# A change to a kernel

A Trainium2 kernel in raw Bass. Each change is traced through the code before it is run; then its result is given, and at the end why.

## The inputs

From the reference program:

~~~python
D_MODEL = 1024
BATCH = 1
SEQ = 256
DEPTH = 2
DEC_BATCH = 8
DEC_SEQ = 8
PAST_LEN = 2048
PAGE_SIZE = 128
MIX_WIDTH = D_MODEL
GLA_HEADS = 4
GLA_WIDTH = MIX_WIDTH // 2
GLA_DV = GLA_WIDTH // GLA_HEADS
GLA_DK = GLA_DV // 2
GLA_KW = GLA_HEADS * GLA_DK
GLA_RANK = 16
GLA_GATE_NORM = 16.0
GDN_HEADS = 4
GDN_WIDTH = MIX_WIDTH - GLA_WIDTH
GDN_DK = GDN_WIDTH // GDN_HEADS
GDN_DV = GDN_DK
CONV_W = 4
CHUNK = 64
PEER_HEADS = 8
PEER_QDIM = 256
PEER_HALF = PEER_QDIM // 2
N_KEYS = 128
N_EXPERTS = N_KEYS * N_KEYS
PEER_TOPK = 16
PEER_BLOCK = 256
PLE_DIM = 256
EPS = 1e-6
SPLIT_SIZES = (GLA_KW, GLA_KW, GLA_WIDTH, GLA_WIDTH, GLA_RANK, 3 * GDN_WIDTH, GDN_WIDTH, GDN_HEADS, GDN_HEADS)
IN_WIDTH = sum(SPLIT_SIZES)
kernel_name = 'hybrid_gla_gdn_peer_step'
~~~

The reference program's inputs, by name, type and shape:

~~~text
x_prompt: float32 [1, 256, 1024]
x_sample: float32 [8, 8, 1024]
state_gla: float32 [2, 8, 4, 64, 128]
state_gdn: float32 [2, 8, 4, 128, 128]
state_conv: float32 [2, 8, 3, 1536]
p_prompt: float32 [2, 1, 256, 256]
p_sample: float32 [2, 8, 8, 256]
norm_mix: float32 [2, 1024]
w_in: float32 [2, 1024, 3608]
w_gla_up: float32 [2, 16, 256]
b_gla_gate: float32 [2, 256]
gla_norm: float32 [2, 128]
conv_w: float32 [2, 4, 1536]
gdn_a_log: float32 [2, 4]
gdn_dt_bias: float32 [2, 4]
gdn_norm: float32 [2, 128]
w_out: float32 [2, 1024, 1024]
norm_ffn: float32 [2, 1024]
w_peer_q: float32 [2, 1024, 2048]
peer_sub_keys: float32 [2, 8, 2, 128, 128]
peer_u: float32 [2, 16384, 1024]
peer_v: float32 [2, 16384, 1024]
norm_ple: float32 [2, 1024]
w_ple_gate: float32 [2, 1024, 1024]
b_ple_gate: float32 [2, 1024]
w_ple_proj: float32 [2, 256, 1024]
norm_final: float32 [1024]
~~~

## The kernel

This version passes the check below. Parts that the changes do not touch are left out, as marked.

~~~python
from contextlib import ExitStack
import concourse.bass as bass
from concourse import mybir
F32 = mybir.dt.float32
U32 = mybir.dt.uint32
ALU = mybir.AluOpType
ACT = mybir.ActivationFunctionType
AX = mybir.AxisListType.X
P = 128
EPS = 1e-6
GATE_NORM = 16.0
LOWEST = -3.0e38
TILES = 3
# ... lines 14 to 16 left out
TOPK = 16
G = 8
WCOLS = 256
RING = 4
BANK = 512
def hybrid_trunk(nc, x_prompt, x_sample, state_gla, state_gdn, state_conv, p_prompt, p_sample,
# ... lines 23 to 26 left out
    DEPTH, NB, HG, DK, DV = state_gla.shape
    HD = state_gdn.shape[2]
    SEQ, D = x_prompt.shape[1:]
    TS = x_sample.shape[1]
    NSAMP = NB * TS
    NT = SEQ + NSAMP
    KD = D // P
    NEXP = peer_u.shape[1]
    HP, NK = peer_sub_keys.shape[1], peer_sub_keys.shape[3]
    PLE = p_prompt.shape[3]
    KP = PLE // P
# ... lines 38 to 49 left out
    STEPS = [HP, HP, HP // 2]
    NSTEP = sum(STEPS)
# ... lines 52 to 57 left out
    B_OUT, B_PQ = 14, 14 + D // WCOLS
    B_PLE = B_PQ + w_peer_q.shape[2] // WCOLS
    ctx = ExitStack()
    with ctx:
# ... lines 62 to 64 left out
        xn = sb("xn", [P, TILES, D])
        aT = sb("aT", [P, KD, TILES * P])
        wring = sb("wring", [P, RING, KD, WCOLS])
        par_rows = sb("par_rows", [P, P])
        par = sb("par", [P, 76])
        PAR_MIX, PAR_FFN, PAR_PLE, PAR_CONV, PAR_GLA, PAR_GDN, PAR_BG = 0, 8, 16, 24, 72, 73, 74
        gain_row = sb("gain_row", [P, D])
        bias_row = sb("bias_row", [1, D])
        pT = sb("pT", [P, KP, TILES * P])
        ident = sb("ident", [P, P])
        twin = sb("twin", [P, P])
# ... lines 76 to 88 left out
        ssq = sb("ssq", [P, 4])
        rstd = sb("rstd", [P, 4])
# ... lines 91 to 120 left out
        def view(off, *dims, rows=P):
            n = 1
            for d in dims:
                n *= d
            assert off + n <= ARENA, (off, dims)
            v = arena[0:rows, off:off + n]
            if len(dims) == 2:
                v = v.rearrange("p (a b) -> p a b", b=dims[1])
            elif len(dims) == 3:
                v = v.rearrange("p (a b c) -> p a b c", b=dims[1], c=dims[2])
            return v
# ... lines 132 to 149 left out
        Z = 21024
# ... lines 151 to 164 left out
        def slot(n, rows=P):
            flat = view(Z + 512 * n, 512) if n < 16 else xflat[:, 512 * (n - 16):512 * (n - 15)]
# ... lines 167 to 169 left out
        def temp(i, which, rows=P):
            return view(14624 + 1024 * i + 512 * which, NH, P, rows=rows)
        def vnew(i, rows=P):
# ... lines 173 to 178 left out
        dvm = [view(Z + 512 * (0, 2, 7, 9)[hd], NB, P, rows=64) for hd in range(NH)]
        def squares(which, i):
            off = Z + 4224 + 512 * i if which == 0 else Z + 512 * (14 + i)
            if which == 1 and i == 2:
                return xflat[:, 0:NH * ROWS[2]]
            return view(off, NH * ROWS[i])
# ... lines 185 to 196 stand in the diff
        onehot = view(24576, 2, TOPK, TOPK)
        cand = view(25088, TOPK, TOPK)
# ... lines 199 to 206 stand in the diff
            behind[HP + 1 + m_] = [(0, m_)]
        behind[NSTEP - 1] = [(2, None)] + [(2, m_) for m_ in range(4)]
        ps = ctx.enter_context(nc.psum_tensor("ps", [P, 8, BANK], F32))
        def bank(n, rows=P, cols=BANK):
            return ps[0:rows, n, 0:cols]
        def heads(n, rows=P, cols=P):
            return ps[0:rows, n, 0:NH * P].rearrange("p (a b) -> p a b", b=P)[:, :, 0:cols]
# ... lines 214 to 229 left out
        rows_loaded = lsem("rows_loaded")
# ... lines 231 to 233 left out
        block_used = lsem("block_used")
# ... lines 235 to 238 left out
        sq_done = lsem("sq_done")
        var_ready = lsem("var_ready")
        std_ready = lsem("std_ready")
        xn_ready = lsem("xn_ready")
        xT_done = lsem("xT_done")
        aT_ready = lsem("aT_ready")
# ... lines 245 to 319 left out
        ds_mm = lsem("ds_mm")
        ds_add = lsem("ds_add")
        stored = [lsem(f"stored_{n}") for n in ("gla_p", "gla_s", "conv_p", "conv_s", "gdn_p", "gdn_s")]
        mix_mm = lsem("mix_mm")
        mix_add = lsem("mix_add")
        q_mm = lsem("q_mm")
        q_out = lsem("q_out")
        key_T = lsem("key_T")
        key_out = lsem("key_out")
        score_mm = lsem("score_mm")
        score_out = lsem("score_out")
# ... lines 331 to 334 left out
        v_loaded = [lsem(f"v_loaded{r}") for r in range(G)]
        u_free = lsem("u_free")
        v_free = lsem("v_free")
# ... lines 338 to 340 left out
        diag_ready = lsem("diag_ready")
# ... lines 342 to 353 left out
            def after(self, ins):
                self.n += 1
                ins.then_inc(self.own, 1)
            def settle(self):
                self.eng.wait_ge(self.own, self.n)
# ... lines 359 to 372 left out
        def _(sp):
# ... lines 374 to 376 left out
            with sp.Fori(0, DEPTH) as layer:
# ... lines 378 to 414 left out
                sp.dma_start(gain_row[:, :], row(norm_ffn, layer).to_broadcast([P, D])
                             ).then_inc(rows_loaded, 16)
                sp.dma_start(bias_row[:, :], row(b_ple_gate, layer)).then_inc(rows_loaded, 16)
                for n in range(RING, B_PQ + RING):
                    load_block(n)
                sp.wait_ge(mix_add, 12)
# ... lines 421 to 426 left out
                sp.sem_inc(met, 1)
                sp.sem_clear(range(first, last + 1))
                sp.drain().then_inc(cleared, 1)
            sp.dma_start(gain_row[:, :], norm_final.rearrange("(o d) -> o d", o=1).to_broadcast([P, D])
                         ).then_inc(rows_loaded, 16)
            sp.wait_ge(xn_ready, 3)
# ... lines 433 to 438 left out
        def _(pool):
# ... lines 440 to 474 left out
            pool.sem_inc(const_ready, 1)
            with pool.Fori(0, DEPTH) as layer:
# ... lines 477 to 495 left out
                pool.dma_start(gla_p[bass.ds(layer, 1), 0, :, :, :].rearrange(
                    "o (r s) k v -> (s k) (o r) v", s=2), gS[:, :, :]).then_inc(stored[0], 16)
# ... lines 498 to 500 left out
                ).then_inc(stored[1], 16)
                pool.wait_ge(conv_rows_ready, 1)
                pool.dma_start(conv_p[bass.ds(layer, 1), 0, :, :].rearrange("o j c -> (o j) c"),
                               conv_rows[0:3, :]).then_inc(stored[2], 16)
                pool.dma_start(conv_s[bass.ds(layer, 1), :, :, :].rearrange("o b j c -> (o b j) c"),
                               conv_rows[3:27, :]).then_inc(stored[3], 16)
# ... lines 507 to 534 left out
                pool.dma_start(gdn_p[bass.ds(layer, 1), 0, :, :, :].rearrange(
                    "o g k v -> k (o g) v"), dS[:, :, :]).then_inc(stored[4], 16)
                pool.wait_ge(ds_add, 8)
                pool.dma_start(gdn_s[bass.ds(layer, 1), :, :, :, :].rearrange(
                    "o b g k v -> k (o b g) v"), dSs.rearrange("p b g v -> p (b g) v")
                ).then_inc(stored[5], 16)
                for done in stored:
                    pool.wait_ge(done, 16)
# ... lines 543 to 549 stand in the diff
                    for par_ in range(2):
                        step = pair * 2 + par_
                        pool.wait_ge(idx_ready, step + 1)
                        for half in range(2):
                            done = step * TOPK + half * G
                            for r in range(G):
                                at = idx_u[:, par_, half * G + r:half * G + r + 1]
                                pool.wait_ge(u_free, done + r + 1)
                                pool.sem_inc(gathers, 1)
                                pool.indirect_dma_start(
                                    urow[:, r, :], None, u_l,
                                    bass.IndirectOffsetOnAxis(ap=at, axis=0)).then_inc(u_loaded[r], 16)
                            for r in range(G):
                                at = idx_u[:, par_, half * G + r:half * G + r + 1]
                                pool.wait_ge(v_free, done + r + 1)
                                pool.sem_inc(gathers, 1)
                                pool.indirect_dma_start(
                                    vrow[:, r, :], None, v_l,
                                    bass.IndirectOffsetOnAxis(ap=at, axis=0)).then_inc(v_loaded[r], 16)
                with pool.Fori(0, NSTEP // 2) as pair:
                    gather_pair(pair)
                pool.wait_ge(u_free, G + NSTEP * TOPK)
                pool.wait_ge(v_free, G + NSTEP * TOPK)
# ... lines 573 to 587 left out
        def solve_tiles(k):
            return (0, 1, 2) if k < INNER else (0, 1)
        def evacuations(upto, who):
# ... lines 591 to 611 stand in the diff
                act.wait_ge(go_mm if which == 0 else do_mm, n + 1)
                if which == 0:
                    act.wait_ge(att_ready, 3)
                act.activation(squares(which, i).rearrange("p (a b) -> p a b", b=R),
                               heads(3 + i, P, R), ACT.Square).then_inc(on_sq, 1)
            def out_log(which, n):
                i = ORDER[which][n]
                act.wait_ge(on_sum, TILES * which + n + 1)
                act.activation(squares(which, i), bank(SUM_BANK[which][n], cols=NH * ROWS[i]), ACT.Ln,
                               bias=eps[:, 0:1], scale=1.0 / P).then_inc(on_ln, 1)
            def out_inverse(which, n):
                act.wait_ge(on_ln, TILES * which + n + 1)
                v = squares(which, ORDER[which][n])
                act.activation(v, v, ACT.Exp, scale=-0.5).then_inc(on_inv, 1)
# ... lines 626 to 634 left out
            with act.Fori(0, DEPTH) as layer:
                own = Steps(act, act_step)
                act.wait_ge(first_T, 2)
# ... lines 638 to 644 stand in the diff
                for n, (name, f, blk) in enumerate(units):
                    b = 2 + n % 4
                    act.wait_ge(unit_mm, n + 1)
                    if name == "lr":
                        ins = act.activation(lrT[:, :], ps[0:RANK, b, 0:NT], ACT.Copy)
# ... lines 650 to 715 left out
                for m in range(5):
                    c = slice(512 * m, 512 * (m + 1))
                    act.activation(l2sq[:, c], qkvc[:, 0:2 * NH, :].rearrange("p a b -> p (a b)")[:, c],
                                   ACT.Square).then_inc(l2_sq, 1)
# ... lines 720 to 724 left out
                for s_ in range(2):
                    v = l2sq[:, NH * NT * s_:NH * NT * (s_ + 1)]
                    act.activation(v, v, ACT.Exp, scale=-0.5).then_inc(l2_inv, 1)
# ... lines 728 to 740 left out
                for i in range(TILES):
                    R = ROWS[i]
                    act.wait_ge(dargs, i + 1)
                    act.activation(temp(i, 0, R)[:, :, 0:R], temp(i, 0, R)[:, :, 0:R], ACT.Exp,
                                   scale=-1.0)
# ... lines 746 to 758 left out
                for k, (to, _, _, who) in enumerate(solve):
                    for i in solve_tiles(k):
                        n += 1
                        if who == "act":
                            R = ROWS[i]
                            act.wait_ge(solve_mm, n)
                            act.activation(slot(to[i], R)[:, :, 0:R], heads(i + 3 * (k % 2), R, R),
                                           ACT.Copy).then_inc(solve_act, 1)
                for i in range(2):
                    act.wait_ge(y_mm, i + 1)
                    act.activation(temp(i, 0), heads(1), ACT.Copy).then_inc(y_out, 1)
                    if i == 0:
                        for done in stored[2:4]:
                            act.wait_ge(done, 16)
                        act.wait_ge(vs_mm, 1)
                        act.activation(vnew(2, 64), heads(7, 64), ACT.Copy).then_inc(vs_ready, 1)
# ... lines 775 to 777 left out
                    act.activation(vnew(i), heads(2), ACT.Copy).then_inc(vn_ready, 1)
# ... lines 779 to 782 left out
                out_inverse(1, 0)
                out_inverse(1, 1)
# ... lines 785 to 811 stand in the diff
                    act.wait_ge(u_free, done + 2 * G)
                    act.activation(gelu[:, par_, c], hid[:, par_, c], ACT.Gelu
                                   ).then_inc(gelu_ready, 1)
                    act.wait_ge(wgt_ready, step * 2 + half + 1)
                    for r in range(G):
                        act.wait_ge(v_free, done + r + 1)
# ... lines 818 to 833 stand in the diff
                                aT[:, k, P * i:P * (i + 1)],
                                ps[:, 6 + k // 4, P * (k % 4):P * (k % 4 + 1)], ACT.Copy,
                                scale=par[:, g0:g0 + 1])
                        ins.then_inc(aT_ready, 1)
                        return
                    n = 4 * i + m
                    act.wait_ge(ple_mm, n + 1)
                    if n >= 2:
# ... lines 842 to 861 stand in the diff
                               accum_out=ssq[:, i:i + 1]).then_inc(sq_done, 1)
            act.wait_ge(var_ready, 1)
# ... lines 864 to 886 stand in the diff
                return t.unsqueeze(2).to_broadcast([R, NH, n])
            def out_norm(which, own):
                gain = par[:, PAR_GLA + which:PAR_GLA + which + 1]
                for n, i in enumerate(ORDER[which]):
# ... lines 891 to 900 left out
                        ins = dve.scalar_tensor_tensor(o4[:, :, NT:NT + R], v3, gain, silu,
                                                       ALU.mult, ALU.mult)
# ... lines 903 to 910 stand in the diff
                own.settle()
                for c in range(2):
                    own.after(dve.match_replace(s_cut[:, c, :], top[:, c, 0:8], s_cur[:, c, :],
                                                LOWEST))
                    own.after(dve.max_index(topi[:, c, 0:8], top[:, c, 0:8], s_cur[:, c, :]))
# ... lines 916 to 953 left out
                own.after(dve.tensor_reduce(pick[:, :, :], onehot[:, :, :, :], AX, ALU.add))
                own.settle()
                own.after(dve.scalar_tensor_tensor(idx_f[:, :], pick[:, 0, :], float(NK),
                                                   pick[:, 1, :], ALU.mult, ALU.add))
                dve.wait_ge(gate_exp, step + 1)
# ... lines 959 to 965 stand in the diff
            def dots(step, par_, half, tile):
                for r in range(G):
                    dve.wait_ge(u_loaded[r], (step * 2 + half + 1) * 16)
                    k = half * G + r
                    dve.tensor_tensor_reduce(
                        out=urow[:, r, :], in0=urow[:, r, :], in1=xn[:, tile, :], scale=1.0,
                        scalar=0.0, op0=ALU.mult, op1=ALU.add,
                        accum_out=hid[:, par_, k:k + 1]).then_inc(u_free, 1)
                dve.wait_ge(gelu_ready, step * 2 + half + 1)
                c = slice(half * G, half * G + G)
                dve.tensor_tensor(wgt[:, par_, c], gelu[:, par_, c], gate[:, par_, c], ALU.mult
                                  ).then_inc(wgt_ready, 1)
            def embed(i, m, own):
                if m is None:
                    dve.wait_ge(v_free, G + TOPK * sum(STEPS[:i + 1]))
# ... lines 981 to 992 stand in the diff
                n = 4 * i + m
                t, g_ = h[:, i, WCOLS * m:WCOLS * (m + 1)], sig[:, n % 2, :]
                dve.wait_ge(ple_sig, n + 1)
# ... lines 996 to 1011 stand in the diff
                dve.wait_ge(first_T, 1)
                dve.tensor_copy(par[:, :], ps[:, 7, 0:76]).then_inc(par_ready, 1)
                dve.wait_ge(first_T, 3)
                hv = halo[:, :, :].rearrange("p f (b t) -> p f b t", b=NB)
                for f in range(NC3):
# ... lines 1017 to 1023 stand in the diff
                                            ad[:, 1, :].unsqueeze(1).to_broadcast([P, TILES, HD]),
                                            ALU.add))
                own.settle()
                dve.sem_inc(y_in, 1)
# ... lines 1028 to 1055 left out
                scale = float(DK) ** -0.5
# ... lines 1057 to 1068 left out
                for f in range(NC3):
# ... lines 1070 to 1086 left out
                    dve.sem_inc(conv_done, 1)
                dve.tensor_copy(tail[:, :, 3:27].rearrange("p f (b j) -> p f b j", b=NB),
                                hv[:, :, :, TS:TS + 3])
                dve.tensor_copy(tail[:, :, 0:3], raw[:, :, SEQ - 3:SEQ]).then_inc(tail_ready, 1)
                dve.wait_ge(tail_ready, 1)
                dve.wait_ge(unit_mm, len(units))
                flat = "p a b -> p (a b)"
# ... lines 1094 to 1107 left out
                for c in range(SEQ // GLA_CHUNK):
                    dve.wait_ge(gU_mm, c + 1)
                    at = GLA_CHUNK * (c + 1) - 1
                    for r in range(2):
                        for s_ in range(2):
                            rows = slice(64 * s_, 64 * s_ + 64)
# ... lines 1114 to 1129 left out
                dve.sem_inc(qk_ready, 1)
                dve.wait_ge(gs_decayed, 1)
                gs4 = gSs[:, :, :].rearrange("p (b r) v -> p b r v", r=2)
                for n in range(8):
                    hd, half = n // 2, n % 2
                    rows = slice(64 * (hd % 2), 64 * (hd % 2) + 64)
                    s_ = gs4[rows, 4 * half:4 * half + 4, hd // 2, :]
                    dve.wait_ge(gs_mm, n + 1)
                    dve.tensor_tensor(s_, s_, ps[rows, n % 3, :].rearrange("p (b v) -> p b v", b=4),
                                      ALU.add).then_inc(gs_add, 1)
                out_norm(0, own)
                for i in range(TILES):
                    R = ROWS[i]
                    dve.wait_ge(bB_mm, i + 1)
                    for hd in range(NH):
                        src, b_row = heads(i, R, R)[:, hd, :], gst[0:R, i, hd:hd + 1]
# ... lines 1146 to 1150 left out
                for done in stored[0:4]:
                    dve.wait_ge(done, 16)
                for i in range(TILES):
# ... lines 1154 to 1172 left out
                    dve.sem_inc(P1_ready, 1)
# ... lines 1174 to 1191 left out
                def r_of(i, k_S, done):
# ... lines 1193 to 1199 left out
                    dve.tensor_tensor(r_, r_, per_head(beta[0:R, i, :], R), ALU.mult
                                      ).then_inc(done, 1)
# ... lines 1202 to 1204 left out
                for k, (to, _, _, who) in enumerate(solve):
                    for i in solve_tiles(k):
                        n += 1
                        R = ROWS[i]
                        src, t = heads(i + 3 * (k % 2), R, R), slot(to[i], R)[:, :, 0:R]
# ... lines 1210 to 1216 left out
                        if who == "+":
                            dve.tensor_tensor(t, src, t, ALU.add).then_inc(solve_dve, 1)
                        else:
                            dve.tensor_copy(t, src).then_inc(solve_dve, 1)
# ... lines 1221 to 1236 left out
                for n in range(12):
                    if n < 8:
                        hd, half = n // 2, n % 2
                        s_ = dSs[:, 4 * half:4 * half + 4, hd, :]
                        dve.wait_ge(ds_mm, n + 1)
                        dve.tensor_tensor(s_, s_, bank(n % 3).rearrange("p (b v) -> p b v", b=4),
                                          ALU.add).then_inc(ds_add, 1)
                    i, m = OUT_ORDER[n // 4], n % 4
                    t = h[:, i, WCOLS * m:WCOLS * (m + 1)]
# ... lines 1246 to 1263 stand in the diff
            dve.tensor_scalar(ssq[:, 0:3], ssq[:, 0:3], 1.0 / D, EPS, ALU.mult, ALU.add
                              ).then_inc(var_ready, 1)
            dve.wait_ge(std_ready, 1)
            dve.wait_ge(rows_loaded, 16)
            dve.reciprocal(rstd[:, 0:3], rstd[:, 0:3]).then_inc(dve_step, 1)
            dve.wait_ge(dve_step, 1)
            for i in range(TILES):
                dve.scalar_tensor_tensor(xn[:, i, :], h[:, i, :], rstd[:, i:i + 1], gain_row[:, :],
                                         ALU.mult, ALU.mult).then_inc(xn_ready, 1)
        @block.tensor
# ... lines 1274 to 1290 stand in the diff
                for k in range(KD):
                    ins = mm(out, wring[:, n % RING, k, c:c + cols], moving(k), k == 0, k == KD - 1)
                return ins
            def out_sum(which, n):
                i = ORDER[which][n]
                pe.wait_ge(on_sq, TILES * which + n + 1)
                before = SUM_BANK[which][:n]
                if SUM_BANK[which][n] in before:
                    pe.wait_ge(on_ln, TILES * which + before.index(SUM_BANK[which][n]) + 1)
# ... lines 1300 to 1302 left out
            with pe.Fori(0, DEPTH) as layer:
                pe.wait_ge(par_loaded, 7 * 16)
                pe.transpose(ps[:, 7, 0:76], par_rows[0:76, :], ident[0:76, 0:76]).then_inc(first_T, 1)
                pe.wait_ge(ptok_loaded, 48)
                for k in range(KP):
                    for i in range(TILES):
                        ins = pe.transpose(ps[:, 5 + k, P * i:P * (i + 1)],
                                           ptok[:, i, P * k:P * (k + 1)], ident[:, :])
                ins.then_inc(first_T, 1)
                pe.wait_ge(hist_loaded, 16)
                for f in range(NC3):
# ... lines 1314 to 1320 stand in the diff
                for n, (name, f, blk) in enumerate(units):
                    b = 2 + n % 4
                    if n >= 4:
                        pe.wait_ge(unit_out, n - 3)
                    if blk is not None:
# ... lines 1326 to 1346 left out
                    if blk is not None and (n + 1 == len(units) or units[n + 1][2] != blk):
                        pe.wait_ge(unit_mm, n + 1)
                        pe.sem_inc(block_used, 1)
# ... lines 1350 to 1426 left out
                for n in range(8):
                    hd, half = n // 2, n % 2
# ... lines 1429 to 1434 left out
                    mm(bank(n % 3), k_tok[0:64, 2, P * (hd // 2):P * (hd // 2 + 1)],
                       vmask[:, hd, 4 * half:4 * half + 4, :]).then_inc(gs_mm, 1)
# ... lines 1437 to 1569 left out
                def sample_states(n):
                    hd, half = n // 2, n % 2
                    if n >= 3:
                        pe.wait_ge(ds_add, n - 2)
                    mm(bank(n % 3), kd[0:64, 2, P * hd:P * (hd + 1)],
                       dvm[hd][:, 4 * half:4 * half + 4, :]).then_inc(ds_mm, 1)
# ... lines 1576 to 1578 left out
                for n in range(12):
# ... lines 1580 to 1590 left out
                    else:
                        pe.wait_ge(mix_add, n - 3)
                    for k in range(KD):
                        ins = mm(bank(MIX_BANK[m], cols=WCOLS), oall[:, k, P * i:P * (i + 1)],
                                 wring[:, (B_OUT + m) % RING, k, :], k == 0, k == KD - 1)
                    ins.then_inc(mix_mm, 1)
                    if n >= 8:
                        pe.wait_ge(mix_mm, n + 1)
# ... lines 1599 to 1664 stand in the diff
                    for k in range(KD):
                        mm(ps[:, b, 0:WCOLS], aT[:, k, P * i:P * (i + 1)],
                           wring[:, blk % RING, k, :], k == 0, False)
                    mm(ps[:, b, 0:WCOLS], ones[0:1, :], bias_row[:, WCOLS * m:WCOLS * (m + 1)],
                       False, True)
                    for k in range(KP):
# ... lines 1671 to 1689 stand in the diff
_INS = ["x_prompt", "x_sample", "state_gla", "state_gdn", "state_conv", "p_prompt", "p_sample",
        "norm_mix", "w_in", "w_gla_up", "b_gla_gate", "gla_norm", "conv_w", "gdn_a_log",
# ... lines 1692 to 1721 left out
~~~

## The check

Each version is built for the chip and then run in the instruction-level simulator with its race detector on. The run must end, and the outputs must be finite and agree with the reference within bounds. A version can fail by a data race, a semaphore race, a deadlock, NaN or inf, wrong values, a read of memory that it has not written, or a refusal by the build. The simulator fills memory that was never written with NaN and refuses most reads of bytes that still belong to an earlier tile.

## Change 1, to the kernel above

~~~diff
--- before.py
+++ after.py
@@ -185,12 +185,13 @@
         ORDER = [(0, 1, 2), (0, 2, 1)]
         SUM_BANK = [(6, 7, 6), (7, 7, 6)]
         MIX_BANK = (3, 7, 6, 5)
+        XT_BANK = [(0, 1), (2, 4), (0, 1)]
         OUT_ORDER = ORDER[1]
         oall = aT
         urow = view(0, G, D)
         vrow = view(G * D, G, D)
         keys_n = view(0, 2 * HP, P)
-        qT = view(G * D, 2 * HP, TILES * P)
+        qT = view(26112, 2, TILES * P)
         scores = view(16384, NSTEP, 2, NK)
         keysT = view(21504, 2 * HP, NK)
         diag = view(23552, G, P)
@@ -199,8 +200,9 @@
         cand2 = view(25344, TOPK * TOPK)
         s_cur = view(25600, 2, NK)
         s_cut = view(25856, 2, NK)
-        w_proj = view(26624, KP, D)
+        w_proj = view(26880, KP, D)
         sig = view(26112, 2, WCOLS)
+        AHEAD = 2
         behind = {HP: [(0, None)], 2 * HP: [(1, None)],
                   2 * HP + 1: [(1, 0), (1, 1)], 2 * HP + 2: [(1, 2), (1, 3)]}
         for m_ in range(4):
@@ -543,7 +545,7 @@
                 pool.wait_ge(mix_add, 12)
                 pool.dma_start(keys_n[:, :, :], peer_sub_keys[bass.ds(layer, 1), :, :, :, :].rearrange(
                     "o g c n d -> n (o g c) d")).then_inc(keys_loaded, 16)
-                pool.wait_ge(score_out, 12)
+                pool.wait_ge(key_T, 4)
                 u_l = peer_u.rearrange("l e d -> (l e) d")
                 v_l = peer_v.rearrange("l e d -> (l e) d")
                 def gather_pair(pair):
@@ -591,21 +593,17 @@
             return sum(len(solve_tiles(k)) for k in range(upto) if (solve[k][3] == "act") == (who == "act"))
         @block.scalar
         def _(act):
-            def norm(use, own):
+            def norm(own):
                 for i in range(TILES):
                     act.activation(xn[:, i, :], h[:, i, :], ACT.Square,
                                    accum_out=ssq[:, i:i + 1]).then_inc(sq_done, 1)
-                act.wait_ge(var_ready, use + 1)
+                act.wait_ge(var_ready, 1)
                 act.activation(rstd[:, 0:3], ssq[:, 0:3], ACT.Sqrt).then_inc(std_ready, 1)
                 for k in range(KD):
-                    act.wait_ge(xT_done, KD * use + k + 1)
-                    src = ps[:, k % 2, 0:TILES * P]
-                    if use == 1:
-                        ins = act.activation(aT[:, k, :], src, ACT.Copy)
-                    else:
-                        g0 = (PAR_MIX if use == 0 else PAR_PLE) + k
-                        ins = act.activation(aT[:, k, :], src, ACT.Copy, scale=par[:, g0:g0 + 1])
-                    ins.then_inc(aT_ready, 1)
+                    act.wait_ge(xT_done, k + 1)
+                    g0 = PAR_MIX + k
+                    act.activation(aT[:, k, :], ps[:, k % 2, 0:TILES * P], ACT.Copy,
+                                   scale=par[:, g0:g0 + 1]).then_inc(aT_ready, 1)
             def out_square(which, n):
                 i = ORDER[which][n]
                 R = ROWS[i]
@@ -638,7 +636,7 @@
                 act.activation(pT[:, 0, :], ps[:, 5, 0:TILES * P], ACT.Copy)
                 act.activation(pT[:, 1, :], ps[:, 6, 0:TILES * P], ACT.Copy).then_inc(pT_ready, 1)
                 act.wait_ge(par_ready, 1)
-                norm(0, own)
+                norm(own)
                 def conv_silu(f):
                     act.wait_ge(conv_done, f + 1)
                     act.activation(qkvc[:, f, :], qkvc[:, f, :], ACT.Silu).then_inc(qkv_act, 1)
@@ -785,27 +783,42 @@
                 out_square(1, 2)
                 out_log(1, 2)
                 out_inverse(1, 2)
-                act.wait_ge(mix_add, 12)
-                norm(1, own)
-                for done in stored[4:6]:
-                    act.wait_ge(done, 16)
-                for n in range(2 * HP):
-                    act.wait_ge(q_mm, n + 1)
-                    src = ps[:, 2 + n % 4, :]
-                    act.activation(qT[:, n, 0:NT], src[:, 0:NT], ACT.Copy)
-                    act.activation(qT[:, n, NT:], src[:, SEQ:NT], ACT.Copy).then_inc(q_out, 1)
-                for n in range(12):
-                    i, m = n // 4, n % 4
-                    act.wait_ge(score_mm, n + 1)
-                    r0, r1, s0 = 0, P, HP * i + 2 * m
-                    if i == 2:
-                        r0, r1, s0 = (0, 64, 16 + 2 * m) if m < 2 else (64, P, 16 + 2 * (m - 2))
-                    act.activation(scores[r0:r1, s0:s0 + 2, :, :].rearrange("p a b c -> p (a b c)"),
-                                   ps[r0:r1, (6 + n % 4) % 8, :], ACT.Copy).then_inc(score_out, 1)
+                for n, i in enumerate(OUT_ORDER):
+                    act.wait_ge(mix_add, 4 * (n + 1))
+                    act.activation(xn[:, i, :], h[:, i, :], ACT.Square,
+                                   accum_out=ssq[:, i:i + 1]).then_inc(sq_done, 1)
+                    act.wait_ge(var_ready, n + 2)
+                    act.activation(rstd[:, i:i + 1], ssq[:, i:i + 1], ACT.Sqrt
+                                   ).then_inc(std_ready, 1)
+                    act.wait_ge(xT_done, KD + n + 1)
+                    for b in range(2):
+                        ins = act.activation(aT[:, 4 * b:4 * b + 4, P * i:P * (i + 1)],
+                                             heads(XT_BANK[n][b]), ACT.Copy)
+                    ins.then_inc(aT_ready, 1)
                 def softmax(step):
                     act.wait_ge(cv_ready, step + 1)
                     act.activation(gexp[:, :], cv[:, :], ACT.Exp, bias=ncv[:, 0:1],
                                    accum_out=esum[:, 0:1]).then_inc(gate_exp, 1)
+                def queries(hd):
+                    for c in range(2):
+                        act.wait_ge(q_mm, 2 * hd + c + 1)
+                        act.activation(qT[:, c, 0:NT], ps[:, 6 + c, 0:NT], ACT.Copy)
+                        act.activation(qT[:, c, NT:], ps[:, 6 + c, SEQ:NT], ACT.Copy
+                                       ).then_inc(q_out, 1)
+                def score(hd):
+                    flat = "p a b c -> p (a b c)"
+                    act.wait_ge(score_mm, hd + 1)
+                    for i in range(2):
+                        act.activation(scores[:, HP * i + hd:HP * i + hd + 1, :, :].rearrange(flat),
+                                       ps[:, 6, 2 * NK * i:2 * NK * (i + 1)], ACT.Copy)
+                    rows, s0 = slice(64 * (hd // 4), 64 * (hd // 4) + 64), 2 * HP + hd % 4
+                    act.activation(scores[rows, s0:s0 + 1, :, :].rearrange(flat),
+                                   ps[rows, 7, 0:2 * NK], ACT.Copy).then_inc(score_out, 1)
+                for hd in range(AHEAD):
+                    queries(hd)
+                    score(hd)
+                    if hd == 0:
+                        softmax(0)
                 def weights(step, par_, half, unit):
                     c = slice(half * G, half * G + G)
                     done = step * TOPK + half * G
@@ -818,16 +831,15 @@
                         k = half * G + r
                         act.activation(diag[:, r, :], unit[:, :], ACT.Copy,
                                        scale=wgt[:, par_, k:k + 1]).then_inc(diag_ready, 1)
-                softmax(0)
                 def embed(i, m):
                     if m is None:
                         act.wait_ge(h_added, i + 1)
                         act.activation(xn[:, i, :], h[:, i, :], ACT.Square,
                                        accum_out=ssq[:, i:i + 1]).then_inc(sq_done, 1)
-                        act.wait_ge(var_ready, 2 + i + 1)
+                        act.wait_ge(var_ready, 4 + i + 1)
                         act.activation(rstd[:, i:i + 1], ssq[:, i:i + 1], ACT.Sqrt
                                        ).then_inc(std_ready, 1)
-                        act.wait_ge(xT_done, 2 * KD + i + 1)
+                        act.wait_ge(xT_done, KD + 3 + i + 1)
                         for k in range(KD):
                             g0 = PAR_PLE + k
                             ins = act.activation(
@@ -842,20 +854,18 @@
                         act.wait_ge(ple_done, n - 1)
                     act.activation(sig[:, n % 2, :], ps[:, 6 + n % 2, 0:WCOLS], ACT.Sigmoid
                                    ).then_inc(ple_sig, 1)
-                def pair_of(pair, unit):
-                    for par_ in range(2):
-                        step = pair * 2 + par_
-                        weights(step, par_, 0, unit)
-                        if not (isinstance(step, int) and step == NSTEP - 1):
-                            softmax(step + 1)
-                        weights(step, par_, 1, unit)
-                        if isinstance(step, int):
-                            for i, m in behind.get(step, ()):
-                                embed(i, m)
-                with act.Fori(0, HP // 2) as pair:
-                    pair_of(pair, ident)
-                for pair in range(HP // 2, NSTEP // 2):
-                    pair_of(pair, ident if pair < HP else twin)
+                for step in range(NSTEP):
+                    unit = ident if step < 2 * HP else twin
+                    weights(step, step % 2, 0, unit)
+                    if step < NSTEP - 1:
+                        softmax(step + 1)
+                    if step + AHEAD < HP:
+                        queries(step + AHEAD)
+                    weights(step, step % 2, 1, unit)
+                    if step + AHEAD < HP:
+                        score(step + AHEAD)
+                    for i, m in behind.get(step, ()):
+                        embed(i, m)
                 meet(act, layer)
             for i in range(TILES):
                 act.activation(xn[:, i, :], h[:, i, :], ACT.Square,
@@ -864,23 +874,23 @@
             act.activation(rstd[:, 0:3], ssq[:, 0:3], ACT.Sqrt).then_inc(std_ready, 1)
         @block.vector
         def _(dve):
-            def norm(use, own):
-                dve.wait_ge(sq_done, TILES * (use + 1))
+            def norm(own):
+                dve.wait_ge(sq_done, TILES)
                 dve.tensor_scalar(ssq[:, 0:3], ssq[:, 0:3], 1.0 / D, EPS, ALU.mult, ALU.add
                                   ).then_inc(var_ready, 1)
-                dve.wait_ge(std_ready, use + 1)
+                dve.wait_ge(std_ready, 1)
                 own.after(dve.reciprocal(rstd[:, 0:3], rstd[:, 0:3]))
                 own.settle()
-                if use == 1:
-                    dve.wait_ge(rows_loaded, 32)
-                for i in range(TILES):
-                    if use == 1:
-                        ins = dve.scalar_tensor_tensor(xn[:, i, :], h[:, i, :], rstd[:, i:i + 1],
-                                                       gain_row[:, :], ALU.mult, ALU.mult)
-                    else:
-                        ins = dve.tensor_scalar(xn[:, i, :], h[:, i, :], rstd[:, i:i + 1], None,
-                                                ALU.mult)
-                    ins.then_inc(xn_ready, 1)
+                for i in range(TILES):
+                    dve.tensor_scalar(xn[:, i, :], h[:, i, :], rstd[:, i:i + 1], None, ALU.mult
+                                      ).then_inc(xn_ready, 1)
+            def tile_rstd(i, before, own):
+                dve.wait_ge(sq_done, before + 3)
+                dve.tensor_scalar(ssq[:, i:i + 1], ssq[:, i:i + 1], 1.0 / D, EPS, ALU.mult,
+                                  ALU.add).then_inc(var_ready, 1)
+                dve.wait_ge(std_ready, before + 1)
+                own.after(dve.reciprocal(rstd[:, i:i + 1], rstd[:, i:i + 1]))
+                own.settle()
             def over_heads(t, R):
                 return t[0:R, 0:R].unsqueeze(1).to_broadcast([R, NH, R])
             def per_head(t, R, n=P):
@@ -903,8 +913,7 @@
                     ins.then_inc(o_ready, 1)
             def pick_experts(step, par_):
                 own = Steps(dve, pick_step)
-                own.after(dve.tensor_copy(s_cur[:, :, :], scores[:, bass.ds(step, 1), :, :]
-                                          .rearrange("p o c n -> p (o c) n")))
+                own.after(dve.tensor_copy(s_cur[:, :, :], scores[:, step, :, :]))
                 own.settle()
                 for c in range(2):
                     own.after(dve.max(top[:, c, 0:8], s_cur[:, c, :]))
@@ -959,7 +968,8 @@
                 own.after(dve.reciprocal(esum[:, 1:2], esum[:, 0:1]))
                 own.settle()
                 dve.tensor_scalar(gate[:, par_, :], gexp[:, :], esum[:, 1:2], None, ALU.mult)
-                dve.wait_ge(v_free, step * TOPK - TOPK + G if not isinstance(step, int) else G)
+                if step > 0:
+                    dve.wait_ge(v_free, step * TOPK - TOPK + G)
                 dve.tensor_scalar(idx_u[:, par_, :], idx_f[:, :], table_base[:, 0:1], None,
                                   ALU.add).then_inc(idx_ready, 1)
                 dve.sem_clear(pick_step)
@@ -981,12 +991,7 @@
                     dve.tensor_tensor(h[:, i, :], h[:, i, :],
                                       ps[:, 2 * i:2 * i + 2, :].rearrange("p a b -> p (a b)"),
                                       ALU.add).then_inc(h_added, 1)
-                    dve.wait_ge(sq_done, 2 * TILES + i + 1)
-                    dve.tensor_scalar(ssq[:, i:i + 1], ssq[:, i:i + 1], 1.0 / D, EPS, ALU.mult,
-                                      ALU.add).then_inc(var_ready, 1)
-                    dve.wait_ge(std_ready, 2 + i + 1)
-                    own.after(dve.reciprocal(rstd[:, i:i + 1], rstd[:, i:i + 1]))
-                    own.settle()
+                    tile_rstd(i, TILES + i + 1, own)
                     dve.tensor_scalar(xn[:, i, :], h[:, i, :], rstd[:, i:i + 1], None, ALU.mult
                                       ).then_inc(xn_ready, 1)
                     return
@@ -996,16 +1001,6 @@
                 own.after(dve.tensor_tensor(g_, g_, ps[:, 6 + n % 2, WCOLS:2 * WCOLS], ALU.mult))
                 own.settle()
                 dve.tensor_tensor(t, t, g_, ALU.add).then_inc(ple_done, 1)
-            def pair_of(pair, tile, own):
-                for par_ in range(2):
-                    step = pair * 2 + par_
-                    dots(step, par_, 0, tile)
-                    if not (isinstance(step, int) and step == NSTEP - 1):
-                        pick_experts(step + 1, 1 - par_)
-                    dots(step, par_, 1, tile)
-                    if isinstance(step, int):
-                        for i, m in behind.get(step, ()):
-                            embed(i, m, own)
             dve.wait_ge(const_ready, 1)
             with dve.Fori(0, DEPTH) as layer:
                 own = Steps(dve, dve_step)
@@ -1017,7 +1012,7 @@
                     ins = dve.tensor_copy(hv[:, f, :, 0:CONV_W - 1], ps[:, 4, 24 * f:24 * (f + 1)]
                                           .rearrange("p (b j) -> p b j", b=NB))
                 ins.then_inc(hist_ready, 1)
-                norm(0, own)
+                norm(own)
                 dve.wait_ge(small_loaded, 80)
                 dve.wait_ge(unit_out, 2)
                 own.after(dve.tensor_tensor(ypos[:, :, :], ba[:, :, HD:2 * HD],
@@ -1246,18 +1241,29 @@
                     dve.wait_ge(mix_mm, n + 1)
                     dve.tensor_tensor(t, t, bank(MIX_BANK[m], cols=WCOLS), ALU.add
                                       ).then_inc(mix_add, 1)
-                norm(1, own)
+                    if m == 3:
+                        tile_rstd(i, n // 4 + 1, own)
+                        if n == 3:
+                            dve.wait_ge(rows_loaded, 32)
+                        dve.scalar_tensor_tensor(xn[:, i, :], h[:, i, :], rstd[:, i:i + 1],
+                                                 gain_row[:, :], ALU.mult, ALU.mult
+                                                 ).then_inc(xn_ready, 1)
                 for n in range(4):
                     dve.wait_ge(key_T, n + 1)
                     dve.tensor_copy(keysT[:, 4 * n:4 * n + 4, :].rearrange("p a b -> p (a b)"),
-                                    bank(6 + n % 2)).then_inc(key_out, 1)
+                                    bank(4 + n % 2)).then_inc(key_out, 1)
                 dve.sem_inc(u_free, G)
-                dve.wait_ge(score_out, 12)
+                dve.wait_ge(score_out, 1)
                 pick_experts(0, 0)
-                with dve.Fori(0, HP // 2) as pair:
-                    pair_of(pair, 0, own)
-                for pair in range(HP // 2, NSTEP // 2):
-                    pair_of(pair, 1 if pair < HP else 2, own)
+                for step in range(NSTEP):
+                    tile = step // HP
+                    dots(step, step % 2, 0, tile)
+                    if step + 1 < NSTEP:
+                        dve.wait_ge(score_out, min(step + 2, HP))
+                        pick_experts(step + 1, (step + 1) % 2)
+                    dots(step, step % 2, 1, tile)
+                    for i, m in behind.get(step, ()):
+                        embed(i, m, own)
                 dve.tensor_scalar(table_base[:, :], table_base[:, :], float(NEXP), None, ALU.add)
                 meet(dve, layer)
             dve.wait_ge(sq_done, 3)
@@ -1274,17 +1280,21 @@
         def _(pe):
             def mm(out, lhsT, rhs, start=True, stop=True):
                 return pe.matmul(out, lhsT, rhs, start=start, stop=stop, skip_group_check=True)
-            def transpose_rows(use):
-                pe.wait_ge(xn_ready, TILES * (use + 1))
+            def transpose_rows():
+                pe.wait_ge(xn_ready, TILES)
                 for k in range(KD):
-                    n = KD * use + k
                     if k >= 2:
-                        pe.wait_ge(aT_ready, n - 1)
+                        pe.wait_ge(aT_ready, k - 1)
                     for i in range(TILES):
                         ins = pe.transpose(ps[:, k % 2, P * i:P * (i + 1)],
                                            xn[:, i, P * k:P * (k + 1)], ident[:, :])
                     ins.then_inc(xT_done, 1)
-                pe.wait_ge(aT_ready, KD * (use + 1))
+                pe.wait_ge(aT_ready, KD)
+            def transpose_tile(i, banks):
+                for k in range(KD):
+                    ins = pe.transpose(heads(banks[k // 4])[:, k % 4, :],
+                                       xn[:, i, P * k:P * (k + 1)], ident[:, :])
+                ins.then_inc(xT_done, 1)
             def arrived(n):
                 pe.wait_ge(w_loaded[n % RING], 16 * (n // RING + 1))
             def product(out, n, c, cols, moving):
@@ -1314,7 +1324,7 @@
                     ins = pe.transpose(ps[:, 4, 24 * f:24 * (f + 1)], hist_rows[:, P * f:P * (f + 1)],
                                        ident[0:24, 0:24])
                 ins.then_inc(first_T, 1)
-                transpose_rows(0)
+                transpose_rows()
                 pe.wait_ge(small_loaded, 80)
                 pe.wait_ge(hist_ready, 1)
                 pe.wait_ge(pT_ready, 1)
@@ -1599,66 +1609,67 @@
                         pe.sem_inc(block_used, 1)
                     if n < 5:
                         sample_states(n + 3)
-                transpose_rows(1)
-                for n in range(2 * HP):
-                    blk = B_PQ + n // 2
-                    arrived(blk)
-                    if n >= 4:
-                        pe.wait_ge(q_out, n - 3)
-                    product(ps[:, 2 + n % 4, 0:NT], blk, P * (n % 2), P, lambda k: aT[:, k, 0:NT]
-                            ).then_inc(q_mm, 1)
-                    if n % 2:
-                        pe.wait_ge(q_mm, n + 1)
-                        pe.sem_inc(block_used, 1)
+                    if n == 6:
+                        pe.wait_ge(ds_add, 7)
+                        pe.wait_ge(xn_ready, TILES + 1)
+                        transpose_tile(OUT_ORDER[0], XT_BANK[0])
+                    if n == 10:
+                        pe.wait_ge(ds_add, 8)
+                        pe.wait_ge(xn_ready, TILES + 2)
+                        transpose_tile(OUT_ORDER[1], XT_BANK[1])
+                pe.wait_ge(xn_ready, TILES + 3)
+                pe.wait_ge(aT_ready, KD + 1)
+                transpose_tile(OUT_ORDER[2], XT_BANK[2])
                 pe.wait_ge(keys_loaded, 16)
                 for n in range(4):
                     if n >= 2:
                         pe.wait_ge(key_out, n - 1)
                     for m in range(4):
-                        ins = pe.transpose(ps[:, 6 + n % 2, P * m:P * (m + 1)],
+                        ins = pe.transpose(ps[:, 4 + n % 2, P * m:P * (m + 1)],
                                            keys_n[:, 4 * n + m, :], ident[:, :])
                     ins.then_inc(key_T, 1)
-                pe.wait_ge(q_out, 2 * HP)
+                pe.wait_ge(aT_ready, KD + 3)
+                def queries(hd):
+                    blk = B_PQ + hd
+                    arrived(blk)
+                    if hd > 0:
+                        pe.wait_ge(score_out, hd)
+                    for c in range(2):
+                        product(ps[:, 6 + c, 0:NT], blk, P * c, P, lambda k: aT[:, k, 0:NT]
+                                ).then_inc(q_mm, 1)
+                    pe.wait_ge(q_mm, 2 * hd + 2)
+                    pe.sem_inc(block_used, 1)
+                def score(hd):
+                    pe.wait_ge(q_out, 2 * hd + 2)
+                    for i in range(TILES):
+                        for c in range(2):
+                            ins = mm(ps[:, 6 + i // 2, 256 * (i % 2) + P * c:
+                                        256 * (i % 2) + P * (c + 1)],
+                                     qT[:, c, P * i:P * (i + 1)], keysT[:, 2 * hd + c, :])
+                    ins.then_inc(score_mm, 1)
+                queries(0)
                 pe.wait_ge(key_out, 4)
-                for n in range(12):
-                    i, m = n // 4, n % 4
-                    if n >= 4:
-                        pe.wait_ge(score_out, n - 3)
-                    for j in range(4):
-                        f = 4 * m + j
-                        ins = mm(ps[:, (6 + n % 4) % 8, P * j:P * (j + 1)],
-                                 qT[:, f, P * i:P * (i + 1)], keysT[:, f, :])
-                    ins.then_inc(score_mm, 1)
-                pe.wait_ge(score_out, 12)
+                score(0)
                 for b in range(6):
                     mm(bank(b), zero[:, :], zero[:, :].unsqueeze(1).to_broadcast([P, 4, P]))
                 pe.sem_inc(v_free, G)
-                def add_pair(pair, tile):
-                    for par_ in range(2):
-                        for half in range(2):
-                            step = pair * 2 + par_
-                            for r in range(G):
-                                pe.wait_ge(v_loaded[r], (step * 2 + half + 1) * 16)
-                                pe.wait_ge(diag_ready, step * TOPK + half * G + r + 1)
-                                for m in range(2):
-                                    ins = mm(bank(2 * tile + m), diag[:, r, :],
-                                             vrow[:, r, BANK * m:BANK * (m + 1)], False, False)
-                                ins.then_inc(v_free, 1)
+                for hd in range(1, AHEAD):
+                    queries(hd)
+                    score(hd)
                 def embed(i, m):
                     if m is None:
                         pe.wait_ge(xn_ready, 2 * TILES + i + 1)
                         if i > 0:
                             pe.wait_ge(ple_done, 4 * i)
-                        for k in range(KD):
-                            ins = pe.transpose(ps[:, 6 + k // 4, P * (k % 4):P * (k % 4 + 1)],
-                                               xn[:, i, P * k:P * (k + 1)], ident[:, :])
-                        ins.then_inc(xT_done, 1)
+                        else:
+                            pe.wait_ge(score_out, HP)
+                        transpose_tile(i, (6, 7))
                         return
                     n, b, blk = 4 * i + m, 6 + (4 * i + m) % 2, B_PLE + m
                     if i == 0:
                         arrived(blk)
                     if m == 0:
-                        pe.wait_ge(aT_ready, 2 * KD + i + 1)
+                        pe.wait_ge(aT_ready, KD + 3 + i + 1)
                         pe.wait_ge(wproj_loaded, 16)
                     if n >= 2:
                         pe.wait_ge(ple_done, n - 1)
@@ -1671,19 +1682,21 @@
                         ins = mm(ps[:, b, WCOLS:2 * WCOLS], pT[:, k, P * i:P * (i + 1)],
                                  w_proj[:, k, WCOLS * m:WCOLS * (m + 1)], k == 0, k == KP - 1)
                     ins.then_inc(ple_mm, 1)
-                def add_rows(step, tile):
-                    for half in range(2):
-                        for r in range(G):
-                            pe.wait_ge(v_loaded[r], (step * 2 + half + 1) * 16)
-                            pe.wait_ge(diag_ready, step * TOPK + half * G + r + 1)
-                            for m in range(2):
-                                ins = mm(bank(2 * tile + m), diag[:, r, :],
-                                         vrow[:, r, BANK * m:BANK * (m + 1)], False, False)
-                            ins.then_inc(v_free, 1)
-                with pe.Fori(0, HP) as step:
-                    add_rows(step, 0)
-                for step in range(HP, NSTEP):
-                    add_rows(step, 1 if step < 2 * HP else 2)
+                def add_rows(step, tile, half):
+                    for r in range(G):
+                        pe.wait_ge(v_loaded[r], (step * 2 + half + 1) * 16)
+                        pe.wait_ge(diag_ready, step * TOPK + half * G + r + 1)
+                        for m in range(2):
+                            ins = mm(bank(2 * tile + m), diag[:, r, :],
+                                     vrow[:, r, BANK * m:BANK * (m + 1)], False, False)
+                        ins.then_inc(v_free, 1)
+                for step in range(NSTEP):
+                    add_rows(step, step // HP, 0)
+                    if step + AHEAD < HP:
+                        queries(step + AHEAD)
+                    add_rows(step, step // HP, 1)
+                    if step + AHEAD < HP:
+                        score(step + AHEAD)
                     for i, m in behind.get(step, ()):
                         embed(i, m)
                 meet(pe, layer)
~~~

### Trace

1. Hunks in order.
- Layout: `XT_BANK` new; `qT` shrinks to 2×384 and moves to 26112; `w_proj` moves 26624→26880; `AHEAD = 2`.
- Pool: the wait before the gathers changes from `score_out` 12 to `key_T` 4.
- ACT `norm`: only the first use remains.
- ACT middle: per-tile norm in `OUT_ORDER`; `queries`/`score` per head on banks 6, 7; the `stored[4:6]` waits are removed.
- ACT `embed` and step loop: counts renumbered, loop unrolled.
- DVE: `tile_rstd` new; `v_free` wait changed; keys read from banks 4, 5; loop unrolled with `score_out` waits.
- PE: `transpose_tile` inside the mix loop; key transposes to banks 4, 5; `queries`/`score` interleaved with `add_rows`; `pe.wait_ge(score_out, 12)` and `pe.wait_ge(q_out, 2 * HP)` removed.

2. Counts per layer. `sq_done`: 3, then 4 to 6 from the mix tiles, then 7 to 9 from `embed`. `var_ready` and `std_ready`: 1, then 2 to 4, then 5 to 7. `tile_rstd(i, n // 4 + 1)` has before = 1, 2, 3, so it waits `sq_done` 4, 5, 6 and `std_ready` 2, 3, 4. In `embed`, before = 4+i gives 7+i and 5+i. ACT waits `var_ready` n+2 and 5+i. `xT_done` and `aT_ready` run 8, then 9 to 11, then 12+i, matching `KD + n + 1` and `KD + 3 + i + 1`. `xn_ready` waits are 4, 5, 6, then 7+i. All counts agree. The DVE `tensor_scalar` on `ssq` follows ACT's write through `sq_done`, and ACT's Square follows the add to `h` through `mix_add`.

3. Does the mix loop deadlock? PE at n=6 waits `ds_add` 7 and `xn_ready` 4. The printed `sample_states(n + 3)` for n<5 supplies `ds_mm` 4 to 8 by n=4. DVE at n=3 runs `tile_rstd`, needing ACT's Square after `mix_add` 4, which ACT reaches after `out_inverse(1, 2)`. PE's waits for tile 1's `o_ready` sit in lines 1580 to 1590, which are left out. DVE raises `ds_add` to 7 at n=6 before waiting on `mix_mm` 7, so no printed cycle forms.

4. Banks of `XT_BANK`. Banks 0, 1 at n=6: the last DVE reads of bank(n%3) there are n=6 (bank 0) and n=4 (bank 1), both covered by `ds_add` 7. But `sample_states(7)` writes bank 7%3 = 1, and DVE reads it at n=7 and raises `ds_add` to 8. This corrects the previous sentence: bank 1's last reader is n=7, not n=4.

5. Follow bank 1. PE issues `sample_states(7)` at mix n=4 (`if n < 5: sample_states(n + 3)`), writing `bank(1)`. DVE reads it at its n=7: `dve.wait_ge(ds_mm, n + 1)`, then `tensor_tensor(s_, s_, bank(n % 3)...)...then_inc(ds_add, 1)`, the eighth increment. PE at n=6 runs `pe.wait_ge(ds_add, 7)`, `pe.wait_ge(xn_ready, TILES + 1)`, then `transpose_tile(0, (0, 1))`, where k=4 to 7 write `heads(1)`, all 512 columns of bank 1. Is `ds_add` 7 enough? The increments are n=0→1, …, n=6→7, n=7→8. `ds_add` 7 covers the n=6 read of bank 0 only. `xn_ready` 4 comes from DVE's n=3. Neither follows the n=7 read. DVE reaches n=7 after `mix_mm` 7, which PE's n=6 matmuls raise just before the transposes; so PE's writes to bank 1 and DVE's read of bank 1 start at about the same time, with no printed wait between them. The wait at n=10 is `ds_add` 8 for banks (2, 4), whose last state read is n=5 (bank 2), so the value 8 appears where it is not needed and 7 where 8 is needed. The Trainium skill's page "PSUM — Partial Sum Buffer" states that a TensorE write and a VectorE read of one bank × quadrant at once raise a collision and return wrong data. One caveat: the branch of PE's mix loop in lines 1580 to 1590 is left out. It cannot supply the order at n=6 by waiting on `mix_add` 8, since that needs PE's own n=7 matmuls; the printed `else` waits `mix_add` n−3 = 3. The mix matmuls use banks 3, 7, 6, 5, and no printed line of that loop waits on `ds_add` 8 before n=10. This is an unordered write against a read on PSUM bank 1, in layer 0.

6. Overwrite of `aT` (= `oall`). ACT writes tile i's columns after `xT_done` 9+n. The transposes come after tile i's mix matmuls on PE, and the Trainium skill's page "TensorE: Matmul & The Clock Gate" says matmuls complete in program order. Tile 0 ends at n=3 (transposed at n=6), tile 2 at n=7 (n=10), tile 1 at n=11. Ordered. The third use of banks (0, 1) waits `aT_ready` 9, closing ACT's first read.

7. Key transposes to banks 4, 5. Bank 4 was filled at n=10 and is read by ACT under `aT_ready` 10. PE before the keys waits `xn_ready` 6, `aT_ready` 9 and `keys_loaded`. `xn_ready` 6 follows `std_ready` 4, the Sqrt ACT issues after the second tile's copies on its FIFO queue; that gives only a same-engine issue order, so it is a possible second race. Bank 5's read (`mix_add` 12) precedes `xn_ready` 6 on DVE and the `keys_loaded` DMA waits on `mix_add` 12. That closes.

8. Zeroing banks 0 to 5: preceded by `aT_ready` 11 and `key_out` 4, which cover all readers. Closed.

9. Banks 6, 7 for `queries`/`score`: PE `queries(hd)` waits `score_out` hd, `score` waits `q_out` 2hd+2, `embed(0, None)` waits `score_out` 8. ACT's `qT` rewrite follows `q_mm`, after the previous score matmuls on PE. For hd=0, banks 6 and 7 had DVE readers up to `mix_add` 11, and `keys_loaded` follows `mix_add` 12. Ordered.

10. Arena. `qT` spans 26112 to 26880 and `w_proj` 26880 to 28928; `ARENA` is left out, so the `view` assert cannot be checked. `sig` overlaps `qT` and is written from step 9 on, after `score_out` 8. The removed `stored[4:6]` waits reach ACT through pool's `stored` waits, `keys_loaded`, `key_T`, and the PE order into `q_mm`. `urow` overlaps `keys_n`; `key_T` 4 closes that.

11. `pick_experts(step + 1)` waits `score_out` min(step+2, 8): step 0 waits 2, supplied by the prologue; step 1 waits 3, supplied by ACT's `score(2)` at its step 0 end, needing only DVE step 0. Steps 16 to 19 read scores from all heads, by then complete. No cycle.

12. Weighing. The counts and most bank reuses close. The unordered pair on bank 1 in step 5 is certain on every schedule, comes in the first layer's mix loop, and precedes the possible bank 4 race. A refusal by the unseen `ARENA` bound cannot be shown. The forecast is a data race on PSUM bank 1 between `transpose_tile(0, (0, 1))` and DVE's n=7 state add.

Verdict before the run: it fails with a data race (chance of passing: 10 in 100).

### Result

The version failed with a data race.

~~~text
PsumBankConflict: PSUM bank conflict (core 0): DVE READ(ps) and the earlier PE WRITE(ps) both use PSUM bank 1, partitions 0-31, and nothing orders them: the earlier instruction is PE instruction #809 and engine DVE is only synchronized with PE instructions through #801.
Prior Instruction I-5523 :  PE Matmult out=[dt.float32@ps_set+896:[[4096, 128], [1, 128]]] in=[dt.float32@ident_set:[[128, 128], [1, 128]], dt.float32@xn_set+896:[[3072, 128], [1, 128]]] start_tensor_calc=True stop_tensor_calc=True is_transpose=True tile_size=(128, 128) tile_position=(0, 0)  update:S[xT_done]++1
Current Instruction I-2675 : DVE TensorTensor wait:S[ds_mm]>=8 out=[dt.float32@arena_set+12960:[[29216, 128], [512, 4], [1, 128]]] in=[dt.float32@arena_set+12960:[[29216, 128], [512, 4], [1, 128]], dt.float32@ps_set+512:[[4096, 128], [1, 512]]] op=AluOpType.add  update:S[ds_add]++1
~~~

## Trying a fix

Step 5 found this fault: PE #809 is the k=7 transpose into bank 1, and I-2675 is DVE's n=7 add waiting `ds_mm` 8. The n=6 wait needs `ds_add` 8. Step 7's indirectly ordered bank 4 gets a direct wait, `aT_ready` `KD + 2`.

~~~diff
--- before.py
+++ after.py
@@ -1611,5 +1611,5 @@
                         sample_states(n + 3)
                     if n == 6:
-                        pe.wait_ge(ds_add, 7)
+                        pe.wait_ge(ds_add, 8)
                         pe.wait_ge(xn_ready, TILES + 1)
                         transpose_tile(OUT_ORDER[0], XT_BANK[0])
@@ -1619,5 +1619,5 @@
                         transpose_tile(OUT_ORDER[1], XT_BANK[1])
                 pe.wait_ge(xn_ready, TILES + 3)
-                pe.wait_ge(aT_ready, KD + 1)
+                pe.wait_ge(aT_ready, KD + 2)
                 transpose_tile(OUT_ORDER[2], XT_BANK[2])
                 pe.wait_ge(keys_loaded, 16)
~~~

The eighth `ds_add` needs `ds_mm` 8, issued at n=4, and DVE's n=6 add, fed by `mix_mm` 7. PE issues both before its new wait, so no cycle forms. `aT_ready` 10 needs only the n=10 transposes. The interleaved queries, the moved `qT` and `w_proj`, and left-out waits have not yet been exercised; a second hidden fault there is the main risk. Chance of passing: 77 in 100.

The patched version passed the check.

The run confirms that `ds_add` 8 orders bank 1 and that no cycle forms; the patched version was not run on a chip. The patch cures the fault. The n=6 transposes give up their overlap with DVE's n=7 state add. No run tested the `aT_ready` hunk alone; `xn_ready` 6 already follows those copies through ACT's order. The n=10 `ds_add` 8 wait is now redundant.

## Why change 1 failed

The rule that decides comes from the message and from the Trainium skill's page "PSUM — Partial Sum Buffer": accesses by two engines to one bank × quadrant must be kept apart by a semaphore. A chip could be harmed, depending on timing: a collision, or transposed `xn` added into `dSs`. Before the change, `transpose_rows(1)` wrote banks 0 and 1 only after `xn_ready` 6, which DVE raised after the whole mix loop.

The trace in hindsight. Step 5 decided it, with the right cause.

Step 4 was false in "n=4 (bank 1), both covered by `ds_add` 7". The step itself corrected the last reader to n=7; the value that covers it is 8.

Steps 3 and 5 rested partly on the left-out branch of PE's mix loop. The first run settles that nothing there orders the pair.

Step 10's `ARENA` doubt is settled: the version was built, and the message shows an arena row of 29216, above 28928.

Step 7's bank 4 suspicion was not tested: the first run stopped at bank 1, and the patched version waits for `aT_ready` 10 directly. Its ground, that `std_ready` 4 gives "only a same-engine issue order", is weak. The patched version still lets a later ACT increment cover an earlier ACT read: the first tile's bank 0 copy has no increment of its own, and the wait for `aT_ready` 10, raised by later copies, also frees bank 0 for the third tile's transposes.

To carry over. When a change moves a PE write earlier into PSUM banks that a rotating loop still uses, list each trip's bank. Check that the wait value covers the last read of every bank written, not only the first.
